# A change to a kernel

A Trainium2 kernel in raw Bass. Each change is traced through the code before it is run; then its result is given, and at the end why.

## The inputs

From the reference program:

~~~python
D_MODEL = 1024
BATCH = 1
SEQ = 256
DEPTH = 2
N_A_LAYERS = DEPTH // 2
N_B_LAYERS = DEPTH - N_A_LAYERS
PLE_DIM = 256
NORM_EPS = 1e-6
GDN_HEADS = 8
GDN_HEAD_DIM = 128
GDN_KEY_DIM = GDN_HEADS * GDN_HEAD_DIM
GDN_VALUE_DIM = GDN_HEADS * GDN_HEAD_DIM
GDN_CONV = 4
GDN_CHUNK = 64
GDN_QKV_DIM = 2 * GDN_KEY_DIM + GDN_VALUE_DIM
GDN_IN_DIM = GDN_QKV_DIM + GDN_VALUE_DIM + 2 * GDN_HEADS
SB_Q_HEADS = 16
SB_KV_HEADS = 4
SB_GROUP = SB_Q_HEADS // SB_KV_HEADS
SB_HEAD_DIM = 64
SB_BLOCK = 128
MOE_GROUPS = 4
MOE_EXPERTS_PER_GROUP = 8
MOE_N_EXPERTS = MOE_GROUPS * MOE_EXPERTS_PER_GROUP
MOE_TOP_K = 2
MOE_D_EXPERT = 256
kernel_name = "yoco_gdn_stickbreak_hmoe"
_drawn_inputs = setup_inputs
def setup_inputs(seed: int = 0) -> dict:
    key = jax.random.key(seed)
    ks = iter(jax.random.split(key, 40))
    def nrm(shape, scale):
        return jax.random.normal(next(ks), shape, jnp.float32) * scale
    def gain(shape):
        return 1.0 + nrm(shape, 0.05)
    dt = jnp.exp(jax.random.uniform(next(ks), (N_A_LAYERS, GDN_HEADS), jnp.float32,
                                    float(np.log(1e-3)), float(np.log(1e-1))))
    return {
        "x": nrm((BATCH, SEQ, D_MODEL), 1.0),
        "p": nrm((DEPTH, BATCH, SEQ, PLE_DIM), 1.0),
        "attn_norm": gain((DEPTH, D_MODEL)),
        "moe_norm": gain((DEPTH, D_MODEL)),
        "ple_norm": gain((DEPTH, D_MODEL)),
        "gdn_w_in": nrm((N_A_LAYERS, D_MODEL, GDN_IN_DIM), D_MODEL ** -0.5),
        "gdn_conv": nrm((N_A_LAYERS, GDN_CONV, GDN_QKV_DIM), GDN_CONV ** -0.5),
        "gdn_a_log": jnp.log(jax.random.uniform(next(ks), (N_A_LAYERS, GDN_HEADS), jnp.float32, 1.0, 16.0)),
        "gdn_dt_bias": dt + jnp.log(-jnp.expm1(-dt)),
        "gdn_o_norm": gain((N_A_LAYERS, GDN_HEAD_DIM)),
        "gdn_w_out": nrm((N_A_LAYERS, GDN_VALUE_DIM, D_MODEL), GDN_VALUE_DIM ** -0.5),
        "kv_norm": gain((D_MODEL,)),
        "w_kv": nrm((D_MODEL, 2 * SB_KV_HEADS * SB_HEAD_DIM), D_MODEL ** -0.5),
        "sb_w_q": nrm((N_B_LAYERS, D_MODEL, SB_Q_HEADS * SB_HEAD_DIM), D_MODEL ** -0.5),
        "sb_w_out": nrm((N_B_LAYERS, SB_Q_HEADS * SB_HEAD_DIM, D_MODEL), (SB_Q_HEADS * SB_HEAD_DIM) ** -0.5),
        "moe_w_group": nrm((DEPTH, D_MODEL, MOE_GROUPS), D_MODEL ** -0.5),
        "moe_b_group": nrm((DEPTH, MOE_GROUPS), 0.01),
        "moe_w_expert": nrm((DEPTH, D_MODEL, MOE_N_EXPERTS), D_MODEL ** -0.5),
        "moe_b_expert": nrm((DEPTH, MOE_N_EXPERTS), 0.01),
        "moe_w_gate": nrm((DEPTH, MOE_GROUPS, MOE_EXPERTS_PER_GROUP, D_MODEL, MOE_D_EXPERT), D_MODEL ** -0.5),
        "moe_w_up": nrm((DEPTH, MOE_GROUPS, MOE_EXPERTS_PER_GROUP, D_MODEL, MOE_D_EXPERT), D_MODEL ** -0.5),
        "moe_w_down": nrm((DEPTH, MOE_GROUPS, MOE_EXPERTS_PER_GROUP, MOE_D_EXPERT, D_MODEL), MOE_D_EXPERT ** -0.5),
        "ple_w_gate": nrm((DEPTH, D_MODEL, D_MODEL), D_MODEL ** -0.5),
        "ple_w_proj": nrm((DEPTH, PLE_DIM, D_MODEL), PLE_DIM ** -0.5),
        "final_norm": gain((D_MODEL,)),
    }
def setup_inputs(seed=0):
    import zlib
    import numpy as np
    out = dict(_drawn_inputs(seed))
    spreads = {}
    factors = {'ple_norm': 3.239, 'moe_b_group': 5.248, 'moe_b_expert': 3.104}
    for name, (base, spread) in spreads.items():
        noise = np.random.default_rng([zlib.crc32(name.encode()), seed]).standard_normal(out[name].shape)
        drawn = base * np.exp(spread * noise) if base else spread * noise
        out[name] = __import__('jax').numpy.asarray(drawn.astype(out[name].dtype))
    for name, factor in factors.items():
        out[name] = (out[name] * factor).astype(out[name].dtype)
    return out
~~~

## The kernel

This version passes the check below. Parts that the changes do not touch are left out, as marked.

~~~python
from contextlib import ExitStack
import concourse.bass as bass
from concourse import mybir
from concourse.alu_op_type import AluOpType as ALU
ACT = mybir.ActivationFunctionType
F32 = mybir.dt.float32
I32 = mybir.dt.int32
AX_X = mybir.AxisListType.X
P = 128
T = 256
TT = T // P
D = 1024
KT = D // P
HALF = 512
NH, DH = 8, 128
CONV = 4
QH, KVH, SD = 16, 4, 64
NG, NE, FE = 4, 32, 256
EPG = NE // NG
CAP = 64
SLOTS = 2 * T
SPAD = SLOTS + CAP
RING = 4
PLE = 256
EPS = 1e-6
BIG = 1e30
LEVELS = [1 << n for n in range(7)]
CHUNKS = ["qk0", "v0", "qk1", "qk2", "v1", "qk3", "z0", "z1", "go0", "go1",
          "pg0.0", "pg0.1", "pp0", "kv", "sq0", "sq1", "so0", "so1", "pg1.0", "pg1.1", "pp1"]
WSLOTS = 3
NORMS = ["attn0", "moe0", "ple0", "attn1", "moe1", "ple1"]
def gdn_plan():
    tiles = 3 * NH + 4
    stream = [("mm", j, k) for j in range(tiles) for k in range(KT)]
    plan, sent = [], 0
    def fill(n):
        nonlocal sent
        plan.extend(stream[sent:sent + n])
        sent = min(sent + n, len(stream))
    def fill_to(j):
        fill(max(0, j * KT - sent))
# ... lines 42 to 48 left out
    fill(12)
    plan.append(("gram", 0, 0))
    fill(4)
    plan.append(("flip", 0, 0))
    fill(4)
    for pair in range(pairs):
        for level in range(1, len(LEVELS)):
            plan.append(("half", pair, level))
            fill(2)
            plan.append(("full", pair, level))
            fill(2)
            if level == 5 and pair + 1 < pairs:
                fill_to(6 * (pair + 2))
                plan.append(("silu", pair + 1, 0))
                fill(4)
            if level == 5 and pair + 1 == pairs:
                fill_to(tiles)
                plan.append(("silu_z", 0, 0))
        plan.append(("new0", pair, 0))
# ... lines 68 to 82 left out
def tile_of(j):
    pair, i = divmod(j, 6)
    kind, head = divmod(i, 2)
    if kind < 2:
        return f"qk{pair}", 256 * kind + 128 * head, 8 * kind + 2 * pair + head
    return f"v{pair // 2}", 256 * (pair % 2) + 128 * head, 16 + 2 * pair + head
def yoco_kernel(nc, x, p, attn_norm, moe_norm, ple_norm, gdn_w_in, gdn_conv, gdn_a_log, gdn_dt_bias,
# ... lines 90 to 93 left out
    with ctx:
        def sb(name, shape, dt=F32):
            return ctx.enter_context(nc.sbuf_tensor(name, shape, dt))
        sems = {}
        def sem(name):
            if name not in sems:
                sems[name] = ctx.enter_context(nc.semaphore(name))
            return sems[name]
        bank = [ctx.enter_context(nc.psum_tensor(f"bank{i}", [P, HALF], F32)) for i in range(8)]
# ... lines 103 to 109 left out
        ident = sb("ident", [P, P])
# ... lines 111 to 139 left out
        blk = slot2[:, 5120:5120 + 7 * P].rearrange("p (n q) -> p n q", q=P)
        mats = region[:, 0:9 * 512].rearrange("p (m n q) -> p m n q", m=9, n=4)
        Lm, Am, LTm, ATm, Tm, Zm, Xm, Dm, LMm = (mats[:, i] for i in range(9))
        v_tok = scr[:, 0:512].rearrange("p (u n) -> p u n", u=4)
        k_tok = scr[:, 512:768].rearrange("p (u n) -> p u n", u=2)
# ... lines 145 to 177 left out
            def by_row(w):
                return w.rearrange("(p k) n -> p k n", k=KT)
            def by_tile(w):
                return w.rearrange("(k p) n -> p k n", p=P)
# ... lines 182 to 204 left out
        def chunk_parts(name):
            if name == "kv":
                slot = wring[:, CHUNKS.index(name) % WSLOTS, :]
                return [(slot.rearrange("p (k n) -> p k n", k=KT), w_kv.rearrange("(p k) n -> p k n", k=KT))]
            return dchunk(name)
        def chunk(name):
            return wring[:, CHUNKS.index(name) % WSLOTS, :].rearrange("p (k n) -> p k n", k=KT)
# ... lines 212 to 215 left out
        def wait_chunk(eng, name):
            eng.wait_ge(sem(f"chunk_landed{CHUNKS.index(name) % WSLOTS}"), landed[name])
# ... lines 218 to 235 left out
        def chain_of(eng, name):
            count = [0]
            def link(ins):
                count[0] += 1
                ins.then_inc(sem(name), 1)
                eng.wait_ge(sem(name), count[0])
            return link
        def over_w(n):
            return (region[:, 0:2048], region[:, 2048:4096], xh_flat)[n]
        over_g = scr[:, 512:1024].rearrange("p (f t) -> p f t", f=2)
        plan = gdn_plan()
        block = ctx.enter_context(nc.Block())
        @block.sync
        def _(sp):
            def load_chunk(n):
                name = CHUNKS[n]
                if n >= WSLOTS:
                    sp.wait_ge(*chunk_used(CHUNKS[n - WSLOTS]))
                for dst, src in chunk_parts(name):
                    sp.dma_start(dst, src).then_inc(sem(f"chunk_landed{n % WSLOTS}"), 16)
            def load_expert(layer, e, slot, which=range(3)):
                for n in which:
                    w = (moe_w_gate, moe_w_up, moe_w_down)[n]
                    flat = w[layer].rearrange("g e a b -> (g e) (a b)").rearrange("e (p n) -> e p n", p=P)
                    src = flat[e, :, :] if isinstance(e, int) else flat[bass.ds(e, 1), :, :].rearrange(
                        "e p n -> (e p) n")
                    name = "expert_gu" if n < 2 else "expert_d"
                    sp.dma_start(moe_w[:, slot, n, :], src).then_inc(sem(f"{name}{slot}"), 16)
            def load_gu(layer, e, slot, used):
                sp.wait_ge(sem("gu_done"), used)
                load_expert(layer, e, slot, (0, 1))
            def load_d(layer, e, b, used):
                sp.wait_ge(sem("down_done"), used)
                for x in range(2):
                    load_expert(layer, e + x, 2 * b + x, (2,))
            def load_experts(layer):
                with sp.Fori(1, NE // RING) as i:
                    for b in range(2):
                        for x in range(2):
                            s = 2 * b + x
                            load_gu(layer, i * RING + s, s, i * RING + (NE * layer - RING + s + 1))
                        load_d(layer, i * RING + (2 * b - 2), 1 - b, i * RING + (NE * layer - RING + 2 * b))
                load_d(layer, NE - 2, 1, NE * layer + NE - 4)
            sp.dma_start(h[:, :, :], x[0].rearrange("(c p) d -> p c d", p=P)).then_inc(sem("x_landed"), 16)
            first, small = sem("first_landed"), sem("small_landed")
            def load_gain(i, g):
                sp.dma_start(gains[:, i, :], g.rearrange("(p k) -> p k", k=KT)).then_inc(small if i else first, 16)
            load_gain(0, attn_norm[0])
            sp.dma_start(conv_rows, gdn_conv[0].rearrange("t (n c) -> (t n) c", c=P)).then_inc(first, 16)
            sp.dma_start(w_ab[:, :, :], gdn_w_in[0].rearrange("(p k) n -> p k n", k=KT)[:, :, 4 * D:4 * D + 16]
                         ).then_inc(first, 16)
            for i, row in enumerate((gdn_a_log, gdn_dt_bias)):
                sp.dma_start(ab_row[:, i, :], row.broadcast_to([P, NH])).then_inc(first, 16)
            load_chunk(0)
            load_chunk(1)
            load_chunk(2)
            for i, g in enumerate((moe_norm[0], ple_norm[0], attn_norm[1], moe_norm[1], ple_norm[1], kv_norm)):
                load_gain(i + 1, g)
            sp.dma_start(o_gain[:, :], gdn_o_norm.broadcast_to([P, DH])).then_inc(small, 16)
            for i in range(2):
                sp.dma_start(b_rt[:, i, 0:NG], moe_b_group[i:i + 1, :].broadcast_to([P, NG])).then_inc(small, 16)
                sp.dma_start(b_rt[:, i, NG:], moe_b_expert[i:i + 1, :].broadcast_to([P, NE])).then_inc(small, 16)
            def load_router(layer):
                rtr = sem("router_landed")
                sp.dma_start(w_rt[:, :, 0:NG], moe_w_group[layer].rearrange("(p k) n -> p k n", k=KT)
                             ).then_inc(rtr, 16)
                sp.dma_start(w_rt[:, :, NG:], moe_w_expert[layer].rearrange("(p k) n -> p k n", k=KT)
                             ).then_inc(rtr, 16)
            def load_p(layer):
                sp.dma_start(p_tok, p[layer, 0].rearrange("(c p) d -> p c d", p=P)).then_inc(sem("p_landed"), 16)
            load_router(0)
            load_expert(0, 0, 0)
            load_expert(0, 1, 1)
            for n in range(WSLOTS, CHUNKS.index("go1") + 1):
                load_chunk(n)
            sp.wait_ge(sem("oT_flip_done"), 4)
            load_p(0)
            load_expert(0, 2, 2, (0, 1))
# ... lines 314 to 317 left out
            for layer in range(2):
                if layer == 1:
                    load_p(1)
                    load_experts(1)
                sp.wait_ge(sem("routed"), layer + 1)
                flag = sp.value_load(over_i[0:1, 0:1], min_val=0, max_val=1)
                with sp.If(flag > 0):
                    with sp.Fori(0, NE) as e:
                        sp.wait_ge(sem(f"over_free{layer}"), e + 1)
                        for n, w in enumerate((moe_w_gate, moe_w_up, moe_w_down)):
                            flat = w[layer].rearrange("g e a b -> (g e) (a b)").rearrange("e (p n) -> e p n", p=P)
                            sp.dma_start(over_w(n), flat[bass.ds(e, 1), :, :].rearrange("e p n -> (e p) n")
                                         ).then_inc(sem(f"over_landed{layer}"), 16)
                if layer == 0:
# ... lines 332 to 335 left out
                    for n in range(CHUNKS.index("kv"), len(CHUNKS)):
                        load_chunk(n)
            sp.wait_ge(sem("ple_h"), 8)
            sp.dma_start(fin_gain, final_norm.rearrange("(a n) -> a n", a=1).broadcast_to([P, D])
                         ).then_inc(sem("fin_gain_landed"), 16)
            for c in range(TT):
                sp.wait_ge(sem("fin_ready"), c + 1)
                sp.dma_start(out[0].rearrange("(c p) d -> p c d", p=P)[:, c, :], fin_out[:, c, :]
                             ).then_inc(sem("out_stored"), 16)
            sp.wait_ge(sem("out_stored"), 32)
        @block.gpsimd
        def _(pool):
            link = chain_of(pool, "pool_chain")
            for t in (ident, upper, below, lower):
                pool.memset(t[:, :], 0.0 if t is ident else 1.0).then_inc(sem("mask_set"), 1)
            pool.memset(half_neg[:, :], -0.5).then_inc(sem("const_set"), 1)
            pool.memset(ones[:, :], 1.0).then_inc(sem("const_set"), 1)
# ... lines 353 to 359 left out
            pool.affine_select(out=lower[:, :], in_=lower[:, :], compare_op=ALU.is_ge, fill=0.0, base=0,
                               pattern=[[-1, P]], channel_multiplier=1).then_inc(sem("const_set"), 1)
            def rsqrt(dst, src, scale, n, ready):
                link(pool.tensor_scalar(dst, src, scale, EPS, ALU.mult, ALU.add))
                pool.tensor_tensor(dst, dst, half_neg[:, 0:n], ALU.pow).then_inc(ready, 1)
            def norm_scale(n):
                pool.wait_ge(sem("sums0"), n + 1)
                pool.wait_ge(sem("sums1"), n + 1)
                rsqrt(rstd[:, :], stat[:, :], 1.0 / D, 2, sem("norm_rstd"))
# ... lines 369 to 406 left out
                def window(e, buf, base):
                    at = pool.value_load(off_i[0:1, bass.ds(e, 1)], min_val=0, max_val=SLOTS)
                    if base is not None:
                        pool.wait_ge(sem("gu_done"), base)
                    pool.tensor_copy(xe[:, buf, :, :], xs[:, :, bass.ds(at, CAP)]).then_inc(sem("xe_ready"), 1)
# ... lines 412 to 419 left out
        def _(act):
            link = chain_of(act, "act_chain")
            exp_ln = "natural_log_exp_and_others"
            def norm_sum(n):
                if n == 3:
                    act.wait_ge(sem("ple_h"), 4)
                elif n:
                    act.wait_ge(sem("h_ready"), 1 if n == 1 else 2)
                else:
                    act.wait_ge(sem("x_landed"), 16)
                act.activation(xh[:, 1].rearrange("p k q -> p (k q)"), h[:, 1, :], ACT.Square,
                               accum_out=stat[:, 1:2]).then_inc(sem("sums1"), 1)
            def norm_apply(n):
                act.wait_ge(sem("norm_rstd"), n + 1)
                act.activation(xh[:, 1], h[:, 1, :].rearrange("p (q k) -> p k q", k=KT), ACT.Copy,
                               scale=rstd[:, 1:2]).then_inc(sem("xh_act"), 1)
            def norm_gain(n, gain, dst, ready, banks=(0, 2)):
                for b in banks:
                    act.wait_ge(sem("norm_flip"), 4 * n + b + 1)
                    act.activation(dst[:, 2 * b, :], bank[b][:, 0:T], ACT.Copy, scale=gains[:, gain, 2 * b:2 * b + 1])
                    act.activation(dst[:, 2 * b + 1, :], bank[b][:, T:2 * T], ACT.Copy,
                                   scale=gains[:, gain, 2 * b + 1:2 * b + 2]).then_inc(sem(ready), 1)
            act.preload_act_table_set(exp_ln)
            norm_sum(0)
# ... lines 444 to 453 left out
            link(act.activation(d[4][:, 0:NH], ab_row[:, 0, :], ACT.Exp))
            act.activation(d[2], d[2], ACT.Exp, scale=-1.0).then_inc(sem("ab_exp"), 1)
            for name, pair, level in plan:
                n = pair * 6 + level - 1
# ... lines 458 to 485 left out
                elif name == "norm":
                    act.wait_ge(sem("sumsq_done"), pair + 1)
                    act.activation(sq[:, 0:512], bank[2][:, :], ACT.Ln, scale=float(DH), bias=eps_t[:, 0:1]
                                   ).then_inc(sem("norm_ln"), 1)
                    act.activation(sq[:, 512:1024], bank[3][:, :], ACT.Ln, bias=eps_t[:, 1:2]
                                   ).then_inc(sem("norm_ln"), 1)
                    act.wait_ge(sem("norm_ln"), 2 * pair + 2)
                    act.activation(sq, sq, ACT.Exp, scale=-0.5).then_inc(sem("norm_exp"), 1)
                    act.wait_ge(sem("decay_diff"), pair + 1)
                    act.activation(Dm, Dm, ACT.Exp, scale=-1.0).then_inc(sem("decay_mat"), 1)
                elif name == "flip":
                    act.wait_ge(sem("flip_done"), 2 * pair + 2)
                    act.activation(ATm.rearrange("p u n -> p (u n)"), bank[3][:, :], ACT.Copy
                                   ).then_inc(sem("AT_ready"), 1)
                elif name == "half":
                    act.wait_ge(sem("half_done"), n + 1)
                    act.activation(Xm.rearrange("p u n -> p (u n)"), bank[4][:, :], ACT.Copy
                                   ).then_inc(sem("X_ready"), 1)
                elif name in ("new0", "new1"):
                    first = int(name[3])
                    act.wait_ge(sem(f"{name}_done"), pair + 1)
                    act.activation(v_new[:, first:4:2, :], bank[7][:, 0:256].rearrange("p (u n) -> p u n", u=2),
                                   ACT.Copy).then_inc(sem(f"{name}_ready"), 1)
                elif name == "state":
                    act.wait_ge(sem("state_done"), pair + 1)
                    act.activation(S_st, bank[5][:, 0:256].rearrange("p (u n) -> p u n", u=2), ACT.Copy
                                   ).then_inc(sem("state_ready"), 1)
                elif name == "turn":
                    act.wait_ge(sem("oT_flip_done"), pair + 1)
                    act.activation(xT[:, 2 * pair:2 * pair + 2, :].rearrange("p k t -> p (k t)"),
                                   bank[3][:, :], ACT.Copy).then_inc(sem("oT_ready"), 1)
            act.wait_ge(sem("small_landed"), 11 * 16)
            for layer in range(2):
                if layer == 1:
# ... lines 520 to 523 left out
                    for c in range(TT):
                        act.wait_ge(sem("kv_done"), c + 1)
                        act.activation(v_sb[:, c, :], bank[4 + c][:, 0:256], ACT.Copy).then_inc(sem("v_ready"), 1)
                    for g in range(2):
                        act.wait_ge(sem("kv_done"), 3 + g)
# ... lines 529 to 538 left out
                    def softplus(hd):
                        act.wait_ge(sem("z_score"), hd + 1)
                        u = soft_u[:, hd % 2, :]
                        if hd >= 2:
                            act.wait_ge(sem("soft_ready"), hd - 1)
                        link(act.activation(u, bank[hd % 3][:, 0:384], ACT.Abs))
                        link(act.activation(u, u, ACT.Exp, scale=-1.0))
                        act.activation(u, u, ACT.Ln, bias=1.0).then_inc(sem("soft_log"), 1)
                    def attn_exp(hd):
                        act.wait_ge(sem("rev_done"), hd + 1)
                        if hd >= 2:
                            act.wait_ge(sem("pv_done"), hd - 1)
                        act.activation(attn[:, hd % 2, :], bank[hd % 3][:, 0:384], ACT.Exp, scale=-1.0
                                       ).then_inc(sem("attn_exp"), 1)
# ... lines 553 to 565 left out
                act.activation(rt[0:NE, 15, :, :].rearrange("p c e -> p (c e)")[:, 0:64], bank[6][0:NE, 0:64],
                               ACT.Copy).then_inc(sem("counts_ready"), 1)
                for k in range(0, KT, 2):
                    act.wait_ge(sem("gather_done"), KT * layer + k + 1)
                    act.activation(xs[:, k, 0:SLOTS], bank[k % 4][:, :], ACT.Copy,
                                   scale=gains[:, 1 + 3 * layer, k:k + 1]).then_inc(sem("xs_act"), 1)
                def gate_silu(x, done, used):
                    act.wait_ge(sem("gu_done"), done)
                    if used is not None:
                        act.wait_ge(sem("hh_ready"), used)
                    act.activation(sg[64:128, x, :], bank[4 + x][0:64, 0:FE], ACT.Silu).then_inc(sem("sg_ready"), 1)
                def turned_out(x, done, used):
                    act.wait_ge(sem("tr_done"), done)
                    if used is not None:
                        act.wait_ge(sem("scat_done"), used)
                    act.activation(hr[:, x, :], bank[6][:, :], ACT.Copy).then_inc(sem("hr_ready"), 1)
                q0 = NE // 2 * layer
                for x in range(2):
# ... lines 584 to 595 left out
                act.wait_ge(sem("p_flip"), layer + 1)
                act.activation(pT.rearrange("p j t -> p (j t)"), bank[5][:, :], ACT.Copy).then_inc(sem("pT_ready"), 1)
                flag = act.value_load(over_i[0:1, 0:1], min_val=0, max_val=1)
                with act.If(flag > 0):
# ... lines 600 to 611 left out
        def _(pe):
            def norm_flip(n):
                pe.wait_ge(sem("xh_act"), n + 1)
                pe.wait_ge(sem("xh_dve"), n + 1)
                for b in range(4):
                    for k in range(2 * b, 2 * b + 2):
                        for c in range(TT):
                            col = T * (k % 2) + P * c
                            ins = pe.transpose(bank[b][:, col:col + P], xh[:, c, k, :], ident[:, :])
                    ins.then_inc(sem("norm_flip"), 1)
            def by_token(dst, src, w, c, ready, kts=KT):
                for k in range(kts):
                    ins = pe.matmul(dst, src[:, k, P * c:P * c + P], w[:, k, :], start=(k == 0),
                                    stop=(k == kts - 1))
                ins.then_inc(ready, 1)
            pe.wait_ge(sem("const_set"), 6)
            norm_flip(0)
            pe.wait_ge(sem("first_landed"), 5 * 16)
            pe.transpose(bank[4][:, 0:96], conv_rows, ident[0:96, 0:96]).then_inc(sem("conv_flip"), 1)
            pe.wait_ge(sem("xT_act"), 2)
            pe.wait_ge(sem("xT_dve"), 2)
# ... lines 633 to 638 left out
            def head(pair, kind, i, c):
                return qkvT[:, 8 * kind + 2 * pair + i, P * c:P * c + P]
            for name, pair, level in plan:
# ... lines 642 to 671 left out
                elif name == "norm":
                    for a in range(2):
                        pe.wait_ge(sem("squares"), 2 * pair + a + 1)
                        if pair and not a:
                            pe.wait_ge(sem("lt_ready"), pair)
                            pe.wait_ge(sem("AT_ready"), pair)
                        ins = pe.matmul(bank[2 + a][:, :], ones[:, :], sq[:, 512 * a:512 * a + 512],
# ... lines 679 to 686 left out
                elif name == "gram":
                    pe.wait_ge(sem("qk_normed"), pair + 1)
                    if pair:
                        pe.wait_ge(sem("q_state_ready"), pair)
                    for kind in (1, 0):
                        for u in range(4):
                            i, c = divmod(u, 2)
                            ins = pe.matmul(bank[6 - kind][:, P * u:P * u + P], head(pair, kind, i, c),
                                            head(pair, 1, i, c), start=True, stop=True)
                    ins.then_inc(sem("gram_done"), 1)
                    pe.wait_ge(sem("decay_diff"), pair + 1)
                    for i in range(2):
                        for c in range(TT):
                            u = 2 * i + c
                            pe.transpose(bank[7][:, P * u:P * u + P], qkvT[:, 16 + 2 * pair + i, P * c:P * c + P],
                                         ident[:, :])
                        ins = pe.transpose(bank[4][:, P * i:P * i + P], head(pair, 1, i, 0), ident[:, :])
                    ins.then_inc(sem("kv_flip_done"), 1)
                elif name == "flip":
                    pe.wait_ge(sem("L_ready"), pair + 1)
                    pe.wait_ge(sem("norm_ln"), 2 * pair + 2)
                    if pair:
                        pe.wait_ge(sem("o_out"), pair)
                    for m, b in ((Lm, 2), (Am, 3)):
                        if m is Am:
                            pe.wait_ge(sem("A_ready"), pair + 1)
                        for u in range(4):
                            ins = pe.transpose(bank[b][:, P * u:P * u + P], m[:, u, :], ident[:, :])
                        ins.then_inc(sem("flip_done"), 1)
                elif name == "half":
                    pe.wait_ge(sem("LM_ready"), n)
                    pe.wait_ge(sem("T_ready"), n)
                    if level == 1:
                        pe.wait_ge(sem("kv_tok"), pair + 1)
                    for u in range(4):
                        ins = pe.matmul(bank[4][:, P * u:P * u + P], LMm[:, u, :], Tm[:, u, :], start=True, stop=True)
                    ins.then_inc(sem("half_done"), 1)
                elif name == "full":
                    pe.wait_ge(sem("X_ready"), n)
                    pe.wait_ge(sem("Z_ready"), pair * 7 + level)
                    if level < 6:
                        for u in range(4):
                            ins = pe.matmul(bank[5][:, P * u:P * u + P], Zm[:, u, :], Xm[:, u, :],
                                            start=True, stop=True)
                        ins.then_inc(sem("fullT_done"), 1)
                    for u in range(4):
                        ins = pe.matmul(bank[6][:, P * u:P * u + P], Xm[:, u, :], Zm[:, u, :], start=True, stop=True)
                    ins.then_inc(sem("fullZ_done"), 1)
                elif name == "new0":
                    pe.wait_ge(sem("Z_ready"), pair * 7 + 7)
                    pe.wait_ge(sem("B0_ready"), pair + 1)
                    for i in range(2):
# ... lines 739 to 796 left out
            for layer in range(2):
# ... lines 798 to 824 left out
                    def score(hd):
                        lo = 64 * (hd % 2)
                        if hd >= 3:
                            pe.wait_ge(sem("attn_exp"), hd - 2)
                        k_, q_ = kT[lo:lo + 64, hd // 4, :], qT[lo:lo + 64, hd // 2, :]
                        b = bank[hd % 3]
                        pe.matmul(b[:, 0:256], k_[:, 0:P], q_, start=True, stop=True)
                        pe.matmul(b[:, 256:384], k_[:, P:T], q_[:, P:T], start=False, stop=True,
                                  skip_group_check=True).then_inc(sem("z_score"), 1)
                    def reverse(hd):
                        pe.wait_ge(sem("soft_ready"), hd + 1)
                        b, s_ = bank[hd % 3], soft[:, hd % 2, :]
                        pe.matmul(b[:, 0:256], lower[:, :], s_[:, 0:256], start=False, stop=False,
                                  skip_group_check=True)
                        pe.matmul(b[:, 128:256], ones[:, :], s_[:, 256:384], start=False, stop=False,
                                  skip_group_check=True)
                        pe.matmul(b[:, 256:384], lower[:, :], s_[:, 256:384], start=False, stop=True,
                                  skip_group_check=True).then_inc(sem("rev_done"), 1)
                    def values(hd):
                        lo, g = 64 * (hd % 2), hd // 4
                        pe.wait_ge(sem("attn_ready"), hd + 1)
                        if hd % 2 == 0 and hd >= 4:
                            pe.wait_ge(sem("sbo_ready"), hd // 2 - 1)
                        a = attn[:, hd % 2, :]
                        o = bank[3 + (hd // 2) % 2][lo:lo + 64, 0:T]
                        pe.matmul(o, v_sb[:, 0, SD * g:SD * g + SD], a[:, 0:256], start=True, stop=False,
                                  skip_group_check=True)
                        pe.matmul(o[:, 128:256], v_sb[:, 1, SD * g:SD * g + SD], a[:, 256:384], start=False,
                                  stop=True, skip_group_check=True).then_inc(sem("pv_done"), 1)
# ... lines 854 to 893 left out
                for k in range(KT):
                    if k >= 4:
                        pe.wait_ge(sem("xs_act" if k % 2 == 0 else "xs_dve"), 4 * layer + (k - 4) // 2 + 1)
                    for c in range(TT):
                        ins = pe.matmul(bank[k % 4][:, :], xh[:, c, k, :], one_hot[:, c, :], start=(c == 0),
# ... lines 899 to 902 left out
                def gate_up(x, s, e1, turn, used):
                    pe.wait_ge(sem(f"expert_gu{s}"), turn * 32 + 32)
                    pe.wait_ge(sem("xe_ready"), e1)
                    if used is not None:
                        pe.wait_ge(sem("hh_ready"), used)
                    w = moe_w[:, s, :, :].rearrange("p a (k f) -> p a k f", k=KT)
                    for k in range(KT):
                        for a in range(2):
                            ins = pe.matmul(bank[4 + x][64 * a:64 * a + 64, 0:FE], xe[:, x, k, :], w[:, a, k, :],
                                            start=(k == 0), stop=(k == KT - 1), skip_group_check=True)
                    ins.then_inc(sem("gu_done"), 1)
                def turn_pair(q1):
                    pe.wait_ge(sem("hh_ready"), q1 * 2)
                    pe.wait_ge(sem("rw_ready"), q1)
                    for c in range(TT):
                        pe.transpose(bank[6][:, 256 + P * c:256 + P * c + P], rw[:, c, :], ident[:, :])
                    for x in range(2):
                        for j in range(2):
                            ins = pe.transpose(bank[6][:, P * x + 64 * j:P * x + 64 * j + 64],
                                               hh[64:128, x, j:FE:2], ident[64:128, 64:128])
                    ins.then_inc(sem("tr_done"), 1)
# ... lines 924 to 936 left out
                    ins.then_inc(sem("down_done"), 1)
                def scatter_half(a, b, ready, first=False, last=False):
                    pe.wait_ge(sem("ye_ready"), ready)
                    for c in range(TT):
                        ins = pe.matmul(bank[2 * c + a][:, :], hr[:, b, 256 + P * c:256 + P * c + P], ye[:, a, :],
                                        start=first, stop=last, skip_group_check=True)
                    ins.then_inc(sem("scat_done"), 1)
# ... lines 944 to 1020 left out
        def _(dve):
            link = chain_of(dve, "dve_chain")
            def norm_sum(n, tiles=(0,)):
                for c in tiles:
                    dve.tensor_tensor_reduce(xh[:, c].rearrange("p k q -> p (k q)"), h[:, c, :], h[:, c, :], 1.0, 0.0,
                                             ALU.mult, ALU.add, stat[:, c:c + 1]).then_inc(sem(f"sums{c}"), 1)
            def norm_gain(n, gain):
                for b in (1, 3):
                    dve.wait_ge(sem("norm_flip"), 4 * n + b + 1)
                    if n == 3:
                        dve.wait_ge(sem("xkv_ready"), b + 1)
                    for k in range(2):
                        ins = dve.tensor_scalar(xT[:, 2 * b + k, :], bank[b][:, T * k:T * k + T],
                                                gains[:, gain, 2 * b + k:2 * b + k + 1], None, ALU.mult)
                    ins.then_inc(sem("xT_dve"), 1)
            def norm_apply(n):
                dve.wait_ge(sem("norm_rstd"), n + 1)
                dve.tensor_scalar(xh[:, 0], h[:, 0, :].rearrange("p (q k) -> p k q", k=KT), rstd[:, 0:1], None,
                                  ALU.mult).then_inc(sem("xh_dve"), 1)
# ... lines 1040 to 1047 left out
            def pairs(t):
                return t.rearrange("p (c h) -> p c h", c=TT)
# ... lines 1050 to 1065 left out
            def add_h(j, done, src, ready=None):
                half, c = divmod(j, 2)
                dve.wait_ge(*done)
                view = h[:, c, HALF * half:HALF * half + HALF]
                ins = dve.tensor_tensor(view, src[:, :], view, ALU.add)
                if ready:
                    ins.then_inc(sem(ready), 1)
                else:
                    link(ins)
            def gate_out(pair):
                o = o_tok[:, :, 2 * pair:2 * pair + 2, :]
                z = zs[:, :, 256 * pair:256 * pair + 256].rearrange("p c (i n) -> p c i n", i=2)
                dve.tensor_tensor(o, o, z, ALU.mult).then_inc(sem("o_gated"), 1)
            for name, pair, level in plan:
# ... lines 1080 to 1115 left out
                    dve.wait_ge(sem("norm_exp"), pair + 1)
                    for a in range(2):
                        view = qkvT[:, 8 * a + 2 * pair:8 * a + 2 * pair + 2, :]
                        ins = dve.tensor_tensor(view, view, sq[:, 512 * a:512 * a + 512].rearrange(
                            "p (u t) -> p u t", u=2), ALU.mult)
                    ins.then_inc(sem("qk_normed"), 1)
                    dve.wait_ge(sem("decay_mat"), pair + 1)
                    link(dve.tensor_tensor(Dm, Dm, lower[:, :].unsqueeze(1).broadcast_to([P, 4, P]), ALU.mult))
                elif name == "gram":
                    dve.wait_ge(sem("gram_done"), pair + 1)
                    for u in range(4):
                        ins = dve.scalar_tensor_tensor(out=Lm[:, u, :], in0=bank[5][:, P * u:P * u + P],
                                                       scalar=beta[:, cols[u]:cols[u] + 1], in1=Dm[:, u, :],
                                                       op0=ALU.mult, op1=ALU.mult)
                    ins.then_inc(sem("L_ready"), 1)
                    dve.tensor_tensor(Am.rearrange(flat), bank[6][:, :], Dm.rearrange(flat), ALU.mult
                                      ).then_inc(sem("A_ready"), 1)
                elif name == "flip":
                    m1 = blk[:, 0:1, :].broadcast_to([P, 4, P])
                    idb = ident[:, :].unsqueeze(1).broadcast_to([P, 4, P])
                    dve.wait_ge(sem("L_ready"), pair + 1)
                    link(dve.tensor_tensor(Tm, Lm, m1, ALU.mult))
                    dve.wait_ge(sem("flip_done"), 2 * pair + 1)
                    dve.tensor_copy(LTm.rearrange(flat), bank[2][:, :]).then_inc(sem("lt_ready"), 1)
                    dve.tensor_tensor(Tm, Tm, idb, ALU.add).then_inc(sem("T_ready"), 1)
                    dve.wait_ge(sem("lt_ready"), pair + 1)
                    dve.tensor_tensor(LMm, LTm, blk[:, 1:2, :].broadcast_to([P, 4, P]), ALU.mult
                                      ).then_inc(sem("LM_ready"), 1)
                    link(dve.tensor_tensor(Zm, LTm, m1, ALU.mult))
                    dve.tensor_tensor(Zm, Zm, idb, ALU.add).then_inc(sem("Z_ready"), 1)
                    dve.wait_ge(sem("kv_flip_done"), pair + 1)
                    link(dve.tensor_copy(v_tok.rearrange(flat), bank[7][:, :]))
                    for i in range(2):
                        ins = dve.tensor_scalar(k_tok[:, i, :], bank[4][:, P * i:P * i + P],
                                                kdec[:, cols[2 * i]:cols[2 * i] + 1], None, ALU.mult)
                    ins.then_inc(sem("kv_tok"), 1)
                    for i in range(2):
                        ins = dve.tensor_scalar(B_in[:, i, :], v_tok[:, 2 * i, :],
                                                beta[:, cols[2 * i]:cols[2 * i] + 1], None, ALU.mult)
                    ins.then_inc(sem("B0_ready"), 1)
                elif name == "half" and level < 6:
                    dve.wait_ge(sem("half_done"), n)
                    dve.tensor_tensor(LMm, LTm, blk[:, level + 1:level + 2, :].broadcast_to([P, 4, P]), ALU.mult
                                      ).then_inc(sem("LM_ready"), 1)
                elif name == "full":
                    if level < 6:
                        dve.wait_ge(sem("fullT_done"), 5 * pair + level)
                        dve.wait_ge(sem("T_ready"), n)
                        dve.tensor_tensor(Tm.rearrange(flat), bank[5][:, :], Tm.rearrange(flat), ALU.add
                                          ).then_inc(sem("T_ready"), 1)
                    dve.wait_ge(sem("fullZ_done"), n)
                    dve.wait_ge(sem("Z_ready"), pair * 7 + level)
                    dve.tensor_tensor(Zm.rearrange(flat), bank[6][:, :], Zm.rearrange(flat), ALU.add
                                      ).then_inc(sem("Z_ready"), 1)
                elif name == "silu_z":
                    dve.wait_ge(sem("z_ready"), 1)
# ... lines 1172 to 1219 left out
            for layer in range(2):
# ... lines 1221 to 1224 left out
                    def soft_sum(hd):
                        dve.wait_ge(sem("soft_log"), hd + 1)
                        if hd >= 2:
                            dve.wait_ge(sem("rev_done"), hd - 1)
                        s_ = soft[:, hd % 2, :]
                        link(dve.scalar_tensor_tensor(out=s_, in0=bank[hd % 3][:, 0:384], scalar=0.0,
                                                      in1=soft_u[:, hd % 2, :], op0=ALU.min, op1=ALU.subtract,
                                                      reverse1=True))
                        view = s_.rearrange("p (b n) -> p b n", n=P)[:, 0:3:2, :]
                        dve.tensor_tensor(view, view, below[:, :].unsqueeze(1).broadcast_to([P, 2, P]), ALU.mult
                                          ).then_inc(sem("soft_ready"), 1)
                    def out_pair(i):
                        dve.wait_ge(sem("pv_done"), 2 * i + 2)
                        dve.tensor_copy(xT[:, i, :], bank[3 + i % 2][:, 0:T]).then_inc(sem("sbo_ready"), 1)
# ... lines 1239 to 1263 left out
                def first_max(hot, vals, m, width):
                    cd = cand[:, :, 0:width]
                    link(dve.tensor_tensor(cd, vals, m.broadcast_to([P, TT, width]), ALU.is_equal))
                    link(dve.tensor_tensor(cd, cd, rev_idx[:, 0:width].unsqueeze(1).broadcast_to([P, TT, width]),
                                           ALU.mult))
                    link(dve.tensor_reduce(c1, cd, AX_X, ALU.max))
                    link(dve.tensor_tensor(hot, cd, c1.broadcast_to([P, TT, width]), ALU.is_equal))
# ... lines 1271 to 1284 left out
                dve.tensor_tensor(chosen, hot1, hot2, ALU.add).then_inc(sem("chosen"), 1)
                dve.tensor_tensor(diff, m2, m1, ALU.subtract).then_inc(sem("pair_diff"), 1)
                dve.wait_ge(sem("group_exp"), layer + 1)
                link(dve.tensor_reduce(gsum, gexp, AX_X, ALU.add))
# ... lines 1289 to 1321 left out
                for k in range(1, KT, 2):
                    dve.wait_ge(sem("gather_done"), KT * layer + k + 1)
                    dve.tensor_scalar(xs[:, k, 0:SLOTS], bank[k % 4][:, :], gains[:, n, k:k + 1], None, ALU.mult
                                      ).then_inc(sem("xs_dve"), 1)
                def scatter_mat(e, used):
                    if used is not None:
                        dve.wait_ge(sem("tr_done"), used)
                    for c in range(TT):
                        for x in range(2):
                            ins = dve.tensor_scalar(rw[:, c, CAP * x:CAP * x + CAP], iota[:, 0:CAP],
                                                    rank[:, c, bass.ds(e + x, 1)], cw[:, c, bass.ds(e + x, 1)],
                                                    ALU.is_equal, ALU.mult)
                    ins.then_inc(sem("rw_ready"), 1)
                def hidden(x, done):
                    dve.wait_ge(sem("sg_ready"), done)
                    dve.tensor_tensor(hh[64:128, x, :], bank[4 + x][64:128, 0:FE], sg[64:128, x, :], ALU.mult
                                      ).then_inc(sem("hh_ready"), 1)
                def rows_out(a, done, used):
                    dve.wait_ge(sem("down_done"), done)
                    if used is not None:
                        dve.wait_ge(sem("scat_done"), used)
                    dve.tensor_copy(ye[:, a, :], bank[7][:, :]).then_inc(sem("ye_ready"), 1)
# ... lines 1344 to 1413 left out
_INS = ["x", "p", "attn_norm", "moe_norm", "ple_norm", "gdn_w_in", "gdn_conv", "gdn_a_log", "gdn_dt_bias",
# ... lines 1415 to 1417 left out
_OUTS = [((1, T, D), "float32")]
def kernel(**inputs):
# ... lines 1420 to 1425 left out
    for name in _INS:
        a = _np.ascontiguousarray(inputs[name])
        arrays[f"in_{name}_dram"] = a
        args.append(nc.dram_tensor(f"in_{name}_dram", a.shape, _mybir.dt.from_np(a.dtype), kind="ExternalInput").ap())
    for i, (shape, dtype) in enumerate(_OUTS):
        dt = _mybir.dt.from_np(_np.dtype(dtype))
        args.append(nc.dram_tensor(f"out_{i}_dram", shape, dt, kind="ExternalOutput").ap())
# ... lines 1433 to 1437 left out
~~~

## The check

Each version is built for the chip and then run in the instruction-level simulator with its race detector on. The run must end, and the outputs must be finite and agree with the reference within bounds. A version can fail by a data race, a semaphore race, a deadlock, NaN or inf, wrong values, a read of memory that it has not written, or a refusal by the build. The simulator fills memory that was never written with NaN and refuses most reads of bytes that still belong to an earlier tile.

## Change 1, to the kernel above

~~~diff
--- before.py
+++ after.py
@@ -55,6 +55,8 @@
         for level in range(1, len(LEVELS)):
             plan.append(("half", pair, level))
             fill(2)
+            if level == 1:
+                plan.append(("flip_a", pair, 0))
             plan.append(("full", pair, level))
             fill(2)
             if level == 5 and pair + 1 < pairs:
@@ -265,16 +267,21 @@
                 sp.wait_ge(sem("gu_done"), used)
                 load_expert(layer, e, slot, (0, 1))
             def load_d(layer, e, b, used):
-                sp.wait_ge(sem("down_done"), used)
+                if used is not None:
+                    sp.wait_ge(sem("down_done"), used)
                 for x in range(2):
                     load_expert(layer, e + x, 2 * b + x, (2,))
+            def load_ring(layer, i, last_used=True):
+                for b in range(2):
+                    for x in range(2):
+                        s = 2 * b + x
+                        load_gu(layer, i * RING + s, s, i * RING + (NE * layer - RING + s + 1))
+                    load_d(layer, i * RING + (2 * b - 2), 1 - b,
+                           i * RING + (NE * layer - RING + 2 * b) if b or last_used else None)
             def load_experts(layer):
-                with sp.Fori(1, NE // RING) as i:
-                    for b in range(2):
-                        for x in range(2):
-                            s = 2 * b + x
-                            load_gu(layer, i * RING + s, s, i * RING + (NE * layer - RING + s + 1))
-                        load_d(layer, i * RING + (2 * b - 2), 1 - b, i * RING + (NE * layer - RING + 2 * b))
+                load_ring(layer, 1, last_used=layer > 0)
+                with sp.Fori(2, NE // RING) as i:
+                    load_ring(layer, i)
                 load_d(layer, NE - 2, 1, NE * layer + NE - 4)
             sp.dma_start(h[:, :, :], x[0].rearrange("(c p) d -> p c d", p=P)).then_inc(sem("x_landed"), 16)
             first, small = sem("first_landed"), sem("small_landed")
@@ -493,8 +500,19 @@
                     act.activation(sq, sq, ACT.Exp, scale=-0.5).then_inc(sem("norm_exp"), 1)
                     act.wait_ge(sem("decay_diff"), pair + 1)
                     act.activation(Dm, Dm, ACT.Exp, scale=-1.0).then_inc(sem("decay_mat"), 1)
+                elif name == "gram":
+                    act.wait_ge(sem("kv_flip_done"), pair + 1)
+                    for i in range(2):
+                        act.activation(k_tok[:, i, :], bank[4][:, P * i:P * i + P], ACT.Copy,
+                                       scale=d[7][:, 2 * pair + i:2 * pair + i + 1]).then_inc(sem("k_tok"), 1)
+                    act.activation(v_tok.rearrange("p u n -> p (u n)"), bank[7][:, :], ACT.Copy
+                                   ).then_inc(sem("v_tok"), 1)
                 elif name == "flip":
-                    act.wait_ge(sem("flip_done"), 2 * pair + 2)
+                    act.wait_ge(sem("L_flip_done"), pair + 1)
+                    act.activation(LTm.rearrange("p u n -> p (u n)"), bank[2][:, :], ACT.Copy
+                                   ).then_inc(sem("lt_ready"), 1)
+                elif name == "flip_a":
+                    act.wait_ge(sem("A_flip_done"), pair + 1)
                     act.activation(ATm.rearrange("p u n -> p (u n)"), bank[3][:, :], ACT.Copy
                                    ).then_inc(sem("AT_ready"), 1)
                 elif name == "half":
@@ -693,7 +711,7 @@
                             i, c = divmod(u, 2)
                             ins = pe.matmul(bank[6 - kind][:, P * u:P * u + P], head(pair, kind, i, c),
                                             head(pair, 1, i, c), start=True, stop=True)
-                    ins.then_inc(sem("gram_done"), 1)
+                        ins.then_inc(sem("gram_done"), 1)
                     pe.wait_ge(sem("decay_diff"), pair + 1)
                     for i in range(2):
                         for c in range(TT):
@@ -707,23 +725,27 @@
                     pe.wait_ge(sem("norm_ln"), 2 * pair + 2)
                     if pair:
                         pe.wait_ge(sem("o_out"), pair)
-                    for m, b in ((Lm, 2), (Am, 3)):
-                        if m is Am:
-                            pe.wait_ge(sem("A_ready"), pair + 1)
-                        for u in range(4):
-                            ins = pe.transpose(bank[b][:, P * u:P * u + P], m[:, u, :], ident[:, :])
-                        ins.then_inc(sem("flip_done"), 1)
+                    for u in range(4):
+                        ins = pe.transpose(bank[2][:, P * u:P * u + P], Lm[:, u, :], ident[:, :])
+                    ins.then_inc(sem("L_flip_done"), 1)
+                elif name == "flip_a":
+                    pe.wait_ge(sem("A_ready"), pair + 1)
+                    for u in range(4):
+                        ins = pe.transpose(bank[3][:, P * u:P * u + P], Am[:, u, :], ident[:, :])
+                    ins.then_inc(sem("A_flip_done"), 1)
                 elif name == "half":
                     pe.wait_ge(sem("LM_ready"), n)
                     pe.wait_ge(sem("T_ready"), n)
                     if level == 1:
-                        pe.wait_ge(sem("kv_tok"), pair + 1)
+                        pe.wait_ge(sem("k_tok"), 2 * pair + 2)
                     for u in range(4):
                         ins = pe.matmul(bank[4][:, P * u:P * u + P], LMm[:, u, :], Tm[:, u, :], start=True, stop=True)
                     ins.then_inc(sem("half_done"), 1)
                 elif name == "full":
                     pe.wait_ge(sem("X_ready"), n)
                     pe.wait_ge(sem("Z_ready"), pair * 7 + level)
+                    if level == 1:
+                        pe.wait_ge(sem("A_ready"), pair + 1)
                     if level < 6:
                         for u in range(4):
                             ins = pe.matmul(bank[5][:, P * u:P * u + P], Zm[:, u, :], Xm[:, u, :],
@@ -1122,39 +1144,39 @@
                     dve.wait_ge(sem("decay_mat"), pair + 1)
                     link(dve.tensor_tensor(Dm, Dm, lower[:, :].unsqueeze(1).broadcast_to([P, 4, P]), ALU.mult))
                 elif name == "gram":
-                    dve.wait_ge(sem("gram_done"), pair + 1)
+                    DBm = Xm
                     for u in range(4):
-                        ins = dve.scalar_tensor_tensor(out=Lm[:, u, :], in0=bank[5][:, P * u:P * u + P],
-                                                       scalar=beta[:, cols[u]:cols[u] + 1], in1=Dm[:, u, :],
-                                                       op0=ALU.mult, op1=ALU.mult)
-                    ins.then_inc(sem("L_ready"), 1)
-                    dve.tensor_tensor(Am.rearrange(flat), bank[6][:, :], Dm.rearrange(flat), ALU.mult
-                                      ).then_inc(sem("A_ready"), 1)
+                        ins = dve.tensor_scalar(DBm[:, u, :], Dm[:, u, :], beta[:, cols[u]:cols[u] + 1], None,
+                                                ALU.mult)
+                    link(ins)
+                    dve.wait_ge(sem("gram_done"), 2 * pair + 1)
+                    dve.tensor_tensor(Lm.rearrange(flat), bank[5][:, :], DBm.rearrange(flat), ALU.mult
+                                      ).then_inc(sem("L_ready"), 1)
                 elif name == "flip":
                     m1 = blk[:, 0:1, :].broadcast_to([P, 4, P])
                     idb = ident[:, :].unsqueeze(1).broadcast_to([P, 4, P])
+                    LTb = bank[2][:, :].rearrange("p (u n) -> p u n", u=4)
                     dve.wait_ge(sem("L_ready"), pair + 1)
                     link(dve.tensor_tensor(Tm, Lm, m1, ALU.mult))
-                    dve.wait_ge(sem("flip_done"), 2 * pair + 1)
-                    dve.tensor_copy(LTm.rearrange(flat), bank[2][:, :]).then_inc(sem("lt_ready"), 1)
                     dve.tensor_tensor(Tm, Tm, idb, ALU.add).then_inc(sem("T_ready"), 1)
-                    dve.wait_ge(sem("lt_ready"), pair + 1)
-                    dve.tensor_tensor(LMm, LTm, blk[:, 1:2, :].broadcast_to([P, 4, P]), ALU.mult
+                    dve.wait_ge(sem("L_flip_done"), pair + 1)
+                    dve.tensor_tensor(LMm, LTb, blk[:, 1:2, :].broadcast_to([P, 4, P]), ALU.mult
                                       ).then_inc(sem("LM_ready"), 1)
-                    link(dve.tensor_tensor(Zm, LTm, m1, ALU.mult))
+                    link(dve.tensor_tensor(Zm, LTb, m1, ALU.mult))
                     dve.tensor_tensor(Zm, Zm, idb, ALU.add).then_inc(sem("Z_ready"), 1)
-                    dve.wait_ge(sem("kv_flip_done"), pair + 1)
-                    link(dve.tensor_copy(v_tok.rearrange(flat), bank[7][:, :]))
-                    for i in range(2):
-                        ins = dve.tensor_scalar(k_tok[:, i, :], bank[4][:, P * i:P * i + P],
-                                                kdec[:, cols[2 * i]:cols[2 * i] + 1], None, ALU.mult)
-                    ins.then_inc(sem("kv_tok"), 1)
+                    dve.wait_ge(sem("gram_done"), 2 * pair + 2)
+                    dve.tensor_tensor(Am.rearrange(flat), bank[6][:, :], Dm.rearrange(flat), ALU.mult
+                                      ).then_inc(sem("A_ready"), 1)
+                elif name == "flip_a":
+                    dve.wait_ge(sem("v_tok"), pair + 1)
                     for i in range(2):
                         ins = dve.tensor_scalar(B_in[:, i, :], v_tok[:, 2 * i, :],
                                                 beta[:, cols[2 * i]:cols[2 * i] + 1], None, ALU.mult)
                     ins.then_inc(sem("B0_ready"), 1)
                 elif name == "half" and level < 6:
                     dve.wait_ge(sem("half_done"), n)
+                    if level == 1:
+                        dve.wait_ge(sem("lt_ready"), pair + 1)
                     dve.tensor_tensor(LMm, LTm, blk[:, level + 1:level + 2, :].broadcast_to([P, 4, P]), ALU.mult
                                       ).then_inc(sem("LM_ready"), 1)
                 elif name == "full":
~~~

### Trace

1. The hunks in order.
- Plan: adds `("flip_a", pair, 0)` between "half" and "full" of level 1.
- SP: `load_d` accepts `None`. `load_ring` peels trip 1 out of the Fori. Semaphores `gu_done`, `down_done`, buffer `moe_w`.
- ACT: new "gram" case writes `k_tok` from bank 4 and `v_tok` from bank 7. "flip" now copies bank 2 to `LTm`. "flip_a" copies bank 3 to `ATm`.
- PE: `gram_done` twice per pair; "flip" split into L (bank 2) and A (bank 3, in "flip_a"); "half" waits `k_tok`; "full" level 1 waits `A_ready`.
- DVE: "gram" puts beta times `Dm` in `Xm` (as `DBm`), then makes `Lm` by one multiply from bank 5. "flip" reads bank 2 directly as `LTb` and makes `Am` from bank 6. "flip_a" makes `B_in`. "half" level 1 waits `lt_ready`.

2. Expert loads. Layer 0, i = 1, b = 0: the old wait was `down_done` >= 4 + (0 - 4 + 0) = 0, always met, so `None` drops nothing. For b = 1 it is 4 - 4 + 2 = 2, kept. Layer 1, i = 1, b = 0: 4 + 32 - 4 = 32, kept by `last_used=layer > 0`. A middle trip, i = 4, and the last, i = 7, keep the old formula. With integer i, expert 4 takes the `flat[e, :, :]` branch, the one `load_expert(0, 0, 0)` uses. Loads per slot are unchanged. Nothing fails here.

3. `gram_done`. For pair 0, kind 1 into bank 5 raises it to 1 and kind 0 into bank 6 to 2; pair 3 gives 7 and 8. DVE waits `2 * pair + 1` before bank 5 and `2 * pair + 2` before bank 6. The Trainium skill states that matmuls complete in program order, so the first value stands for bank 5. The removed wait counted both banks; its two readers now each have one.

4. `DBm = Xm`. Could an old reader or writer of `Xm` still be live? The last PE reader is "full" of level 6 in the previous pair, whose `fullZ_done` DVE waited for, and PE had waited for `X_ready` before it. The next ACT write of `Xm` follows `half_done`, which follows PE's wait on `LM_ready`, raised by DVE only after `L_ready` shows that `DBm` has been read. `link(ins)` orders the four writes before the multiply. Both directions are ordered.

5. `k_tok` and `v_tok` on ACT. It waits `kv_flip_done` >= `pair + 1`, raised by the last bank 4 transpose after the four into bank 7. PE's "half" reuses bank 4 after `k_tok` >= 2 for pair 0, or 8 for pair 3: two increments per pair, matching. Bank 7 is next written by "new0", which waits `B0_ready`, raised by DVE after `v_tok`. That closes the loss of `kv_tok` for bank 7. The scale changes from `kdec[:, cols[2 * i]...]` to `d[7][:, 2 * pair + i...]`; the definitions of `d`, `kdec` and `cols` are left out, so the identity of those columns cannot be settled. ACT accepts PSUM input and a per-partition scale.

6. Old readers of these tiles: gram of pair 1 on PE waits `q_state_ready`, but the entries between "new0" and the next gram are left out (`gdn_plan` in part). Nothing printed shows a reader after it.

7. Bank 3 and `flip_a`. PE "flip" still waits `norm_ln` and `o_out` earlier in the same queue. `A_ready` comes from DVE "flip", earlier in the plan than "flip_a". ACT copies after `A_flip_done`. Is there a cycle? PE half 1 needs `LM_ready`, `T_ready` and `k_tok`, all from entries no later than flip. DVE half 1 needs `half_done` and `lt_ready`; ACT gives `lt_ready` in "flip", before its own half. "full" needs `A_ready`, already given. No cycle in the printed entries. Whether a "turn" entry lies between flip and flip_a is in left-out lines.

8. Bank 6. `Am` is read from it in DVE "flip"; the first overwrite is `fullZ` at level 1, now behind `A_ready`. Bank 5 was read before `L_ready`, which PE waited for in "flip". Both banks are covered.

9. Bank 2, the bank with two readers. ACT: `act.wait_ge(sem("L_flip_done"), pair + 1)` and then the Copy of `bank[2][:, :]` into `LTm`. DVE: `dve.wait_ge(sem("L_flip_done"), pair + 1)` and then `LMm` and `Zm` from `LTb`, also bank 2 over all 128 partitions. Is either ordered after the other? ACT signals `lt_ready`; DVE first waits for it in "half" at level 1, after both of its bank 2 reads. ACT waits for no `LM_ready` or `Z_ready` before its copy. PE "half" and everything behind it come later on both queues. So nothing orders the pair.

10. Do two reads matter? The bytes agree, so as data there is no hazard. As bank access there is: the Trainium skill's PSUM page says that a ScalarE read and a VectorE read of one bank and 32-partition quadrant at once raise `PSUM_COLLISION`, reads against reads included, and that colliding readers mostly get wrong data. Pair 0 shows the window: `L_flip_done` becomes 1, ACT starts a 512-column copy, and DVE starts `LMm` on the same value unless its `Tm` work delays it.

11. Does the printed kernel otherwise keep the engines apart? In `norm_gain`, ACT takes banks 0 and 2 by default and DVE takes 1 and 3. For n == 3 DVE waits `xkv_ready` before reading a bank, although it writes only `xT`. `softplus` and `soft_sum` are separated by `soft_log`, and `gate_silu` and `hidden` by `sg_ready`. In the old text only DVE read bank 2 in "flip". Each of these keeps ACT and DVE off one bank together; the new bank 2 pair does not.

12. Bank 2 reuse and `LTm`. The next "norm" on PE waits `lt_ready`, and PE's earlier waits on `LM_ready` and `Z_ready` cover DVE's reads, so the overwrite is safe. `LTm` has its first DVE reader behind the new `lt_ready` wait. Neither changes step 9.

13. Weighing. Counts, `Xm` reuse, bank 4 to 7 handovers and SP loads close. Step 5's `d[7]` and the left-out plan entries stay open without evidence of fault. The unordered ACT and DVE reads of bank 2 occur in every pair, starting with pair 0, before any output exists. The forecast is a PSUM bank conflict reported at bank 2; the remaining doubt is whether the detector counts two reads.

Verdict before the run: it fails with a data race (chance of passing: 34 in 100).

### Result

The version failed with a data race.

~~~text
PsumBankConflict: PSUM bank conflict (core 0): DVE READ(bank2) and the earlier Activation READ(bank2) both use PSUM bank 2, partitions 0-31, and nothing orders them: the earlier instruction is Activation instruction #26 and engine DVE is only synchronized with Activation instructions through #22.
Prior Instruction I-917 : ACT Activation wait:S[L_flip_done]>=1 out=[dt.float32@region_set+1024:[[4608, 128], [1, 512]]] in=[dt.float32@bank2_set:[[512, 128], [1, 512]], 0, 1, 0] func=ActivationFunctionType.Copy  update:S[lt_ready]++1
Current Instruction I-4086 : DVE TensorTensor wait:S[L_flip_done]>=1 out=[dt.float32@region_set+4096:[[4608, 128], [1, 512]]] in=[dt.float32@bank2_set:[[512, 128], [1, 512]], dt.float32@moe_w_set+17536:[[24576, 128], [0, 4], [1, 128]]] op=AluOpType.mult  update:S[LM_ready]++1
~~~

## Trying a fix

Step 9 found it: Activation #26 (I-917, `lt_ready`) and DVE I-4086 (`LM_ready`) both read bank 2 after `L_flip_done` >= 1; DVE knows Activation only through #22. ACT needs a wait behind both DVE reads; `Z_ready` >= `7 * pair + 1` supplies it, keeping DVE's direct reads.

~~~diff
--- before.py
+++ after.py
@@ -510,4 +510,5 @@
                 elif name == "flip":
                     act.wait_ge(sem("L_flip_done"), pair + 1)
+                    act.wait_ge(sem("Z_ready"), 7 * pair + 1)
                     act.activation(LTm.rearrange("p u n -> p (u n)"), bank[2][:, :], ACT.Copy
                                    ).then_inc(sem("lt_ready"), 1)
~~~

`Z_ready` rises once in "flip" and six times in "full", so pair 0 needs 1 and pair 3 needs 22. That increment follows both DVE reads, and DVE first waits for `lt_ready` in the later "half", so no cycle arises. The next increment depends on ACT's `Xm` copy, behind this wait. The remaining risk is a hidden fault in the `d[7]` scale or the left-out plan entries around "turn" and `v_tok`. Chance of passing: 82 in 100.

The patched version passed the check.

The run confirms that the added wait orders the two bank 2 readers; the patched version was not run on a chip. The patch cures the fault. It gives up ACT's overlap with DVE's bank 2 reads and holds ACT through the `Zm` add too, which reads no PSUM. DVE's direct reads stay. Moving DVE's `lt_ready` wait before `LMm` would also order the pair, but would delay those reads behind ACT's copy.

## Why change 1 failed

The rule that decides is the one in the checker's message: two engines may not use one bank and quadrant unordered, reads included. The Trainium skill's PSUM page agrees. Before the change only DVE read bank 2 in "flip", and later steps used the `LTm` copy. On a chip the harm comes when the reads overlap: that page measures the pairing as `PSUM_COLLISION`, with mostly wrong data. No chip run is shown.

The trace in hindsight. Step 9 decided it, and step 10 gave the rule for two reads. The recounts in steps 2, 3 and 5 hold: the `down_done` thresholds are 0, 2 and 32, `gram_done` reaches 7 and 8 in pair 3, and `k_tok` reaches 8. The first result settles the doubt in step 13: the detector does count two reads. The `d[7]` scale in step 5 and the plan entries left open in steps 6 and 7 rested on lines not shown; the patched version keeps them and passes, so they hold in the simulator for these inputs. The trace named no second fault, and none showed.

To carry over. When a change leaves two engines using one PSUM bank and quadrant, as here where the copy moved to ACT while DVE began to read the bank directly, check that semaphores order the two against each other and not only against the writer, since even two reads by ScalarE and VectorE collide when they overlap in time.
